# A change to a kernel

A Trainium2 kernel in raw Bass. Each change is traced through the code before it is run; then its result is given, and at the end why.

## The inputs

From the reference program:

~~~python
D_MODEL = 1024
BATCH = 1
SEQ = 256
DEPTH = 1
D_MIX = D_MODEL
CONV_WIDTH = D_MIX // 2
CONV_GROUPS = 8
CONV_K = 3
GLA_WIDTH = D_MIX - CONV_WIDTH
GLA_HEADS = 4
GLA_DV = GLA_WIDTH // GLA_HEADS
GLA_DK = GLA_DV // 2
GLA_RANK = 16
GLA_NORMALIZER = 16.0
GLA_CHUNK = 64
N_EXPERTS = 32
TOP_K = 4
D_FF = D_MODEL
SWIGLU_LIMIT = 7.0
SWIGLU_ALPHA = 1.702
MOE_BLOCK = 256
RMS_EPS = 1e-5
D_IN = 3 * CONV_WIDTH + 2 * GLA_HEADS * GLA_DK + 2 * GLA_WIDTH + GLA_RANK
kernel_name = "hybrid_conv_gla_moe_block"
_drawn_inputs = setup_inputs
def setup_inputs(seed: int = 0) -> dict:
    key = jax.random.key(seed)
    ks = jax.random.split(key, 17)
    f32 = jnp.float32
    def nrm(k, shape, scale):
        return jax.random.normal(k, shape, f32) * scale
    return {
        "x": nrm(ks[0], (BATCH, SEQ, D_MODEL), 1.0),
        "norm_mix_g": 1.0 + nrm(ks[1], (DEPTH, D_MODEL), 0.02),
        "w_in": nrm(ks[2], (DEPTH, D_MODEL, D_IN), D_MODEL ** -0.5),
        "conv_w": nrm(ks[3], (DEPTH, CONV_K, CONV_WIDTH), CONV_K ** -0.5),
        "w_gk_up": nrm(ks[4], (DEPTH, GLA_RANK, GLA_HEADS * GLA_DK), GLA_RANK ** -0.5),
        "b_gk_up": nrm(ks[5], (DEPTH, GLA_HEADS * GLA_DK), 0.1),
        "gla_norm_g": 1.0 + nrm(ks[6], (DEPTH, GLA_DV), 0.02),
        "w_out": nrm(ks[7], (DEPTH, D_MIX, D_MODEL), D_MIX ** -0.5),
        "norm_ffn_g": 1.0 + nrm(ks[8], (DEPTH, D_MODEL), 0.02),
        "w_router": nrm(ks[9], (DEPTH, D_MODEL, N_EXPERTS), D_MODEL ** -0.5),
        "b_router": nrm(ks[10], (DEPTH, N_EXPERTS), 0.01),
        "w_gate_up": nrm(ks[11], (DEPTH, N_EXPERTS, D_MODEL, 2 * D_FF), D_MODEL ** -0.5),
        "b_gate_up": nrm(ks[12], (DEPTH, N_EXPERTS, 2 * D_FF), 0.02),
        "w_down": nrm(ks[13], (DEPTH, N_EXPERTS, D_FF, D_MODEL), D_FF ** -0.5),
        "b_down": nrm(ks[14], (DEPTH, N_EXPERTS, D_MODEL), 0.02),
        "norm_final_g": 1.0 + nrm(ks[15], (D_MODEL,), 0.02),
    }
def setup_inputs(seed=0):
    import zlib
    import numpy as np
    out = dict(_drawn_inputs(seed))
    spreads = {}
    factors = {'gla_norm_g': 3.248,
     'b_router': 2.917,
     'b_gate_up': 6.225,
     'b_down': 7.204,
     'norm_final_g': 2.868}
    for name, (base, spread) in spreads.items():
        noise = np.random.default_rng([zlib.crc32(name.encode()), seed]).standard_normal(out[name].shape)
        drawn = base * np.exp(spread * noise) if base else spread * noise
        out[name] = jnp.asarray(drawn.astype(out[name].dtype))
    for name, factor in factors.items():
        out[name] = (out[name] * factor).astype(out[name].dtype)
    return out
~~~

## The kernel

This version passes the check below. Parts that the changes do not touch are left out, as marked.

~~~python
import numpy as np
import concourse.bass as bass
from concourse import mybir
from contextlib import ExitStack
P = 128
D = 1024
T = 256
TT = T // P
KT = D // P
CONV = 512
CT = CONV // P
TAPS = 3
HEADS = 4
DK = 64
DV = 128
PAIRS = HEADS // 2
CH = 64
NCH = T // CH
RANK = 16
QUAD = 32
# ... lines 21 to 33 left out
COL_BGK, COL_GLA, COL_CONV, COL_FFN = 0, 2, 3, 3 + TAPS * CT
NCOLS = COL_FFN + KT
FIRST_KS = ((0, 1), (1, 2), (2, 4), (4, KT))
GPAD = 64
CHUNK = 4096
SLOT_BYTES = 4 * CHUNK
RING = 12
BIG = 3.0e38
# ... lines 42 to 47 stand in the diff
ORDER = (FREE, 2, 3, 4, 5, 6, 7, 8, 9, 0, 1, 10)
IN_PARTS = {10: 2, 12: 4, 13: 2, 14: 2, 15: 2, 16: 2, 17: 2}
QUARTER = 256
BY_K = CHUNK // KT
# ... lines 52 to 60 left out
def mix_slot(m):
    return m % MIX_SLOTS
# ... lines 63 to 66 left out
LOAD_ORDER = load_order()
# ... lines 68 to 77 left out
        self.first, self.odd = first, odd
# ... lines 79 to 90 left out
    for g, (it, j) in enumerate(LOAD_ORDER):
# ... lines 92 to 106 left out
def build(nc, x, x_cols, cols_in, w_qk, w_in, w_gk_down, w_gk_up, w_out, w_router, b_router, w_expert, b_gate_up, w_down_last, b_down, norm_final_g, out):
# ... lines 108 to 117 left out
    with ctx:
        def sem(name):
            return ctx.enter_context(nc.semaphore(name))
        def at(name, shape, offset, dt=f32):
            return nc.alloc_sbuf_tensor_at(name, shape, dt, offset=LOW + offset)
        def row(names, offset, limit):
            made = []
            for name, shape, dt in names:
                made.append(at(name, shape, offset, dt))
                offset += -(-4 * int(np.prod(shape[1:])) // 32) * 32
            assert offset <= limit, (names[0][0], offset, limit)
            return made
        def slot_at(i):
            return KEPT + ORDER.index(i) * SLOT_BYTES
# ... lines 132 to 136 left out
        y_t = at("y_t", [P, KT, T], 8192)
# ... lines 138 to 161 left out
        br_bc, lg, left, ex = row((
            ("br_bc", [P, E], f32), ("lg", [P, TT, E], f32), ("left", [P, TT, E], f32),
            ("ex", [P, TT, E], f32)), 18432, 20480)
        gk, la, lb, e_neg, e_rem, k_rem, reset, wgk, gkl = row((
            ("gk", [P, PAIRS, T], f32), ("la", [P, PAIRS, T], f32), ("lb", [P, PAIRS, T], f32),
# ... lines 167 to 178 stand in the diff
        g_t, sil, conv, u_t = row((
            ("g_t", [P, HEADS, T], f32), ("sil", [P, HEADS, T], f32), ("conv", [P, CT, T], f32),
            ("u_t", [P, CT, T], f32)), slot_at(9), slot_end(9))
        junk = at("junk", [P, D], slot_at(9))
        diag = at("diag", [P, TT, P], slot_at(9) + 2 * 4096)
        g_h, u_pad, wr, wr_g, bc, parts_sb, ident4 = row((
# ... lines 185 to 188 left out
        h_t = g_h[:, GPAD:GPAD + KT * T].rearrange("p (k t) -> p k t", k=KT)
# ... lines 190 to 201 left out
        bank = [ctx.enter_context(nc.psum_tensor(f"bank{i}", [P, 512], f32)) for i in range(4)]
# ... lines 203 to 209 left out
        s_small = sem("small_loaded")
# ... lines 211 to 213 left out
        s_slot = [sem(f"slot{i}_loaded") for i in range(RING)]
# ... lines 215 to 218 left out
        s_v0 = sem("v_weights_first_half_loaded")
# ... lines 220 to 232 left out
        s_pj = sem("projected")
        s_pk = sem("v_kept")
        s_pkd = sem("projection_scaled")
# ... lines 236 to 241 stand in the diff
        s_cs = sem("log_sums_ready")
        s_ex = sem("decays_ready")
        s_dec = sem("decayed_ready")
        s_kt = sem("k_transposed")
        s_krow = sem("k_row_ready")
        s_kv = sem("kv_ready")
        s_st = sem("state_ready")
        s_sc = sem("scores_ready")
        s_sck = sem("scores_kept")
        s_mask = sem("scores_masked")
        s_o = sem("o_ready")
# ... lines 253 to 261 stand in the diff
        s_partk = sem("partial_logits_kept")
        s_id4 = sem("stacked_identity_ready")
        s_lg = sem("logits_ready")
# ... lines 265 to 311 left out
        s_fin = sem("out_ready_dve")
        s_fin1 = sem("out_ready_act")
        s_slot1x = sem("slot_table_ready")
# ... lines 315 to 328 stand in the diff
        @block.sync
        def _(sp):
            for i, (k0, k1) in enumerate(FIRST_KS):
                c = slice(GPAD + k0 * T if i else 0, GPAD + k1 * T)
                src = x_cols[P * c.start:P * c.stop].rearrange("(p n) -> p n", p=P)
                sp.dma_start(g_h[:, c], src).then_inc(s_xc[i], 16)
            sp.dma_start(wgk[:, :, :], w_gk_down.rearrange("p (k r) -> p k r", k=KT)).then_inc(s_small, 16)
            sp.dma_start(wgu[:, :, :], w_gk_up.rearrange("r (a p) -> r a p", p=P)).then_inc(s_small, 16)
            for t in range(TT):
                sp.dma_start(xs[:, t, :], x_v[:, t, :]).then_inc(s_x[t], 16)
            for c in range(1, MIX_CHUNKS):
                if c == MIX_SLOTS:
                    sp.dma_start(ring[FREE][:, :], w_expert[0, 0][:, 0:CHUNK]).then_inc(s_slot[FREE], 16)
                if c >= MIX_SLOTS:
                    sp.wait_ge(s_pj, PROJ.index((c - MIX_SLOTS, 1)) + 1)
                src = w_in[c - 1] if c < WO else w_out[c - WO]
                if c == VV:
                    h = slice(0, CHUNK // 2)
                    sp.dma_start(ring[mix_slot(VV)][:, h], src[:, h]).then_inc(s_v0, 16)
                    h = slice(CHUNK // 2, CHUNK)
                    sp.dma_start(ring[mix_slot(VV)][:, h], src[:, h]).then_inc(s_slot[mix_slot(VV)], 16)
                    continue
                sp.dma_start(ring[mix_slot(c)][:, :], src).then_inc(s_slot[mix_slot(c)], 16)
            def load(it, j, e, c=slice(0, CHUNK)):
                at_c = slice(j % 2 * CHUNK + c.start, j % 2 * CHUNK + c.stop)
                if isinstance(e, int):
                    src = w_expert[e, j // 2][:, at_c]
                else:
                    src = w_expert[ds(e, 1), j // 2, :, at_c].rearrange("e p n -> p (e n)")
                sp.dma_start(ring[expert_slot(it, j)][:, c], src).then_inc(s_slot[expert_slot(it, j)], 16)
            def load_loop():
                with sp.Fori(LOOP_FROM, LOOP_TO, 2) as first:
                    for odd in range(2):
                        for i in range(ITEM_CHUNKS // 2):
                            sp.wait_ge(s_used, first * ITEM_CHUNKS + (odd * ITEM_CHUNKS + 2 * i + 1 - RING + 1))
# ... lines 364 to 381 stand in the diff
                        sp.wait_ge(s_ygla, 2)
                    elif g == 7:
# ... lines 384 to 390 stand in the diff
                        sp.wait_ge(s_op, 4)
                    elif g == 11:
                        sp.wait_ge(s_lg, 2)
                    elif g not in IN_PARTS:
                        sp.wait_ge(s_used, g - RING + 1)
                    if g in IN_PARTS:
                        parts = IN_PARTS[g]
# ... lines 398 to 408 left out
                    elif (it, j) in PIECES:
                        ends = PIECES[it, j]
                        for p in range(len(ends) - 1):
                            c = slice(ends[p], ends[p + 1])
                            at_c = slice(j % 2 * CHUNK + ends[p], j % 2 * CHUNK + ends[p + 1])
                            src = w_down_last[j - 4][:, c] if (it, j // 4) == (E - 1, 1) else w_expert[it, j // 2][:, at_c]
                            sp.dma_start(ring[expert_slot(it, j)][:, c], src).then_inc(s_piece[it, j][p], 16)
# ... lines 416 to 438 left out
        def _(pool):
            steps = [0]
            def link(ins):
                steps[0] += 1
                ins.then_inc(s_pool, 1)
                pool.wait_ge(s_pool, steps[0])
# ... lines 445 to 455 left out
            pool.affine_select(out=reset[:, :, :], in_=reset[:, :, :], compare_op=ALU.is_gt, fill=0.0,
                               base=0, pattern=[[0, PAIRS * NCH], [1, CH]], channel_multiplier=0).then_inc(s_const, 1)
# ... lines 458 to 485 left out
        def _(act_e):
            act_e.preload_act_table_set("natural_log_exp_and_others")
            for i, (k0, k1) in enumerate(FIRST_KS):
                c = slice(k0 * HALF, k1 * HALF)
                src = w_qk[P * c.start:P * c.stop].rearrange("(p n) -> p n", p=P)
                act_e.dma_start(ring[mix_slot(QK)][:, c], src).then_inc(s_qk[i], 16)
            act_e.dma_start(cols[:, :], cols_in).then_inc(s_cols, 16)
# ... lines 493 to 496 left out
            def rsqrt(t, total, plus):
                roots[0] += 1
                c = slice(t, t + 1)
                act_e.activation(lnv[:, c], total, ACT.Ln, scale=1.0 / D, bias=plus).then_inc(s_lv, 1)
                act_e.wait_ge(s_lv, roots[0])
                act_e.activation(root[:, c], lnv[:, c], ACT.Exp, scale=-0.5).then_inc(s_rs, 1)
# ... lines 503 to 515 left out
            def keep_v(n):
                i = PROJ[n][1]
                act_e.wait_ge(s_pj, n + 1)
                act_e.activation(v_row[:, i, :], bank[n % 4][:, :], ACT.Copy, scale=rstd[:, i:i + 1]).then_inc(s_pk, 1)
            act_e.wait_ge(s_gkb, 1)
            act_e.activation(la[:, :, :], gk[:, :, :], ACT.Abs).then_inc(s_sp, 1)
            act_e.wait_ge(s_sp, 1)
            act_e.activation(lb[:, :, :], la[:, :, :], ACT.Exp, scale=-1.0).then_inc(s_sp, 1)
            act_e.wait_ge(s_sp, 2)
            act_e.activation(la[:, :, :], lb[:, :, :], ACT.Ln, bias=one_c[:, 0:1]).then_inc(s_ln, 1)
            keep_v(3)
            act_e.wait_ge(s_cs, 1)
            act_e.activation(e_pos[:, :, :], lb[:, :, :], ACT.Exp, scale=1.0 / NORMALIZER).then_inc(s_ex, 1)
# ... lines 529 to 540 stand in the diff
                act_e.activation(o, bank[5 + i][:, :].rearrange("p (a t) -> p a t", a=2), ACT.Ln,
# ... lines 542 to 547 stand in the diff
                act_e.copy(h_t[:, k0:k1, t * P:(t + 1) * P],
                           dst_bank[:, c0:c0 + (k1 - k0) * P].rearrange("p (a t) -> p a t", t=P)).then_inc(s_trA, 1)
            def square_part(i, c0, c1, junk):
                act_e.wait_ge(s_x2, 2 + i + 1)
# ... lines 552 to 559 left out
            act_e.copy(parts_sb[:, :], bank[4][:, P:2 * P]).then_inc(s_partk, 1)
# ... lines 561 to 569 left out
            act_e.activation(ex[:, :, :], ex[:, :, :], ACT.Exp).then_inc(s_le, 1)
            for f in range(2):
                act_e.wait_ge(s_xg, 1)
                act_e.copy(x_row[:, f * 256:(f + 1) * 256], bank[3][:, f * 256:(f + 1) * 256]).then_inc((s_xr_a, s_xr)[f], 1)
            act_e.preload_act_table_set("sigmoid_and_others")
            def keep_gathered(it):
                act_e.wait_ge(s_xg, it + 1)
                act_e.copy(x_row[:, :], bank[3][:, :]).then_inc(s_xr, 1)
            def keep_p_t(it):
                act_e.wait_ge(s_pt, it + 1)
                act_e.copy(p_t_of(it)[:, :], bank[3][:, 0:T]).then_inc(s_ptk, 1)
            def keep_gate_up(it, h):
                act_e.wait_ge(s_used, used_after(it, 2 * h + 1))
                act_e.copy(gu_sb[:, h, :], bank[h][:, :]).then_inc(s_guk, 1)
            def sigmoid(it, h):
                act_e.wait_ge(s_gl, it * 2 + (h + 1))
                act_e.activation(act_of(it)[:, 4 * h:4 * h + 4, :], gu_b[:, 0, :, :], ACT.Sigmoid, scale=ALPHA).then_inc(s_sig, 1)
            def keep_z(it):
                act_e.wait_ge(s_dn, it + 1)
                act_e.copy(z[:, :], bank[0][:, :]).then_inc(s_z, 1)
# ... lines 590 to 652 left out
            def scale(t, c0, c1):
                act_e.activation(y_out[:, t, c0:c1], y_out[:, t, c0:c1], ACT.Copy, scale=rstd[:, t:t + 1]).then_inc(s_fin1, 1)
# ... lines 655 to 661 left out
        def _(dve):
            steps = [0]
            def link(ins):
                steps[0] += 1
                ins.then_inc(s_dve, 1)
                dve.wait_ge(s_dve, steps[0])
            made = [0]
            def rstd_of(t, total, plus):
                c = slice(t, t + 1)
                dve.tensor_scalar(var[:, c], total, -0.5 / D, plus, ALU.mult, ALU.add).then_inc(s_rstd, 1)
# ... lines 672 to 676 left out
                dve.scalar_tensor_tensor(out=rstd[:, c], in0=tmp2[:, c], scalar=1.5, in1=root[:, c],
                                         op0=ALU.add, op1=ALU.mult).then_inc(s_rstd, 1)
                dve.wait_ge(s_rstd, made[0] + 3)
                made[0] += 3
            for i, (k0, k1) in enumerate(FIRST_KS):
                dve.wait_ge(s_xc[i], 16)
                for k in range(k0, k1):
                    dve.tensor_scalar(h_t[:, k, :], h_t[:, k, :], g_mix[:, k:k + 1], None, ALU.mult).then_inc(s_h, 1)
# ... lines 685 to 691 left out
            dve.tensor_copy(bc[:, :], bank[7][:, 0:T]).then_inc(s_bck, 1)
            dve.wait_ge(s_bck, 1)
            def twice(row):
                return row[:, :].rearrange("p (a t) -> p a t", a=1).broadcast_to([P, 2, T])
            def keep_scaled(n):
                what, i = PROJ[n]
                dve.wait_ge(s_pj, n + 1)
# ... lines 699 to 711 stand in the diff
            ins.then_inc(s_gkb, 1)
            dve.wait_ge(s_const, 2)
            dve.wait_ge(s_ln, 1)
            link(dve.scalar_tensor_tensor(out=lb[:, :, :], in0=gk[:, :, :], scalar=0.0, in1=la[:, :, :],
                                          op0=ALU.min, op1=ALU.subtract))
# ... lines 717 to 723 left out
            dve.tensor_tensor(gk_c, lb_c[:, :, CH - 1:CH].broadcast_to([P, PAIRS * NCH, CH]), lb_c,
                              ALU.subtract).then_inc(s_cs, 1)
            dve.wait_ge(s_pkd, 3)
            dve.wait_ge(s_ex, 1)
            dve.scalar_tensor_tensor(out=q_dec[:, :, :], in0=qk[:, 0, :, :], scalar=DK ** -0.5, in1=e_pos[:, :, :],
                                     op0=ALU.mult, op1=ALU.mult).then_inc(s_dec, 1)
            dve.wait_ge(s_ex, 2)
# ... lines 731 to 739 stand in the diff
                for c in range(2):
                    r = slice(CH * c, CH * (c + 1))
                    dve.tensor_copy(sc[r, :, b:HEADS:2, r], src[r, :, :, r]).then_inc(s_sck, 1)
            for n in range(NCH - 1):
                dve.wait_ge(s_kv, n + 1)
                kv = bank[(6, 7, 4)[n]][:, :].rearrange("p (a b v) -> p a b v", a=PAIRS, b=2)
                for b in range(2):
# ... lines 747 to 749 left out
                    else:
                        for a in range(PAIRS):
                            last = (n + 1) * CH - 1
                            ins = dve.scalar_tensor_tensor(out=state[r, n, a, b, :], in0=state[r, n - 1, a, b, :],
                                                           scalar=e_pos[r, a, last:last + 1], in1=kv[r, a, b, :],
                                                           op0=ALU.mult, op1=ALU.add)
                ins.then_inc(s_st, 1)
# ... lines 757 to 775 stand in the diff
                        src = u_pad[:, c, j:j + T]
                        if j == 0:
                            ins = dve.tensor_scalar(conv[:, c, :], src, w, None, ALU.mult)
                        else:
# ... lines 780 to 786 stand in the diff
                link(dve.tensor_tensor(o_r[:, r, :], bank[(7, 4)[i]][:, :].rearrange("p (a t) -> p a t", a=2),
# ... lines 788 to 797 stand in the diff
                              ALU.mult).then_inc(s_wr, 1)
            dve.tensor_reduce(ident4[:, :], ident[:, :].rearrange("p (c e) -> p e c", c=SPLITS), AX.X, ALU.add).then_inc(s_id4, 1)
            def add_out(n, t, c0, c1, src):
                dve.wait_ge(s_op, n + 1)
                dve.tensor_tensor(xs[:, t, c0:c1], xs[:, t, c0:c1], src, ALU.add).then_inc(s_x2, 1)
# ... lines 803 to 833 left out
            dve.tensor_copy(h_t[:, 6:8, P:T], bank[6][:, 2 * P:4 * P].rearrange("p (a t) -> p a t", a=2)).then_inc(s_trD, 1)
# ... lines 835 to 845 left out
            dve.tensor_tensor(gates[:, :, :], ex[:, :, :],
                              ngt[:, :].rearrange("p (t a) -> p t a", a=1).broadcast_to([P, TT, E]), ALU.mult).then_inc(s_gtk, 1)
# ... lines 848 to 857 left out
            def keep_turned(it):
                dve.wait_ge(s_xT, it + 1)
                g = cols[:, COL_FFN:COL_FFN + KT].rearrange("p (a f s) -> p a f s", a=2, s=1)
                dve.tensor_tensor(x_t_of(it)[:, :, :].rearrange("p (a f) s -> p a f s", a=2),
                                  bank[3][:, :].rearrange("p (f a s) -> p a f s", f=4, a=2),
                                  g.broadcast_to([P, 2, 4, SLOTS]), ALU.mult).then_inc(s_xt, 1)
# ... lines 864 to 941 left out
            def times_g(h, t, done):
                def part(x):
# ... lines 944 to 976 left out
            def mean_square(t):
                c = slice(t, t + 1)
                dve.wait_ge(s_sq, 3 + t)
                dve.tensor_scalar(var[:, c], ssh[:, 1, c], 1.0 / D, tmp2[:, c], ALU.mult, ALU.add).then_inc(s_tot, 1)
# ... lines 981 to 992 left out
        def _(pe):
            mm = nc.tensor.matmul
            pe.wait_ge(s_ones, 1)
# ... lines 996 to 1045 stand in the diff
                    pe.wait_ge(s_h, k + 1)
                    for m in ms:
                        ins = mm(bank[m // 2][:, m % 2 * T:(m % 2 + 1) * T], w[:, k, m * P:(m + 1) * P], h_t[:, k, :],
                                 start=k == 0 and m % 2 == 0, stop=k == KT - 1, skip_group_check=True)
                return ins
            for i, (k0, k1) in enumerate(FIRST_KS):
                pe.wait_ge(s_qk[i], 16)
                if k1 < KT:
                    project_qk(range(4), range(k0, k1))
# ... lines 1055 to 1080 stand in the diff
                for b in range(2):
                    h = 2 * a + b
                    ins = mm(bank[(6, 7, 4)[n]][DK * b:DK * (b + 1), h * DV:(h + 1) * DV],
                             k_row[r, n // 2, a * P + b * DK:a * P + (b + 1) * DK],
# ... lines 1085 to 1092 left out
            for b in range(2):
                if b == 1:
                    pe.wait_ge(s_st, 1)
                r = slice(DK * b, DK * (b + 1))
                for a in range(PAIRS):
                    for t in range(TT):
                        for c in range(2):
                            c0 = (a * TT + t) * P + c * CH
                            tokens = slice(t * P + c * CH, t * P + (c + 1) * CH)
# ... lines 1102 to 1109 stand in the diff
                    for t in range(TT):
                        h = 2 * a + b
                        c0 = a * T + t * P
                        mm(bank[(7, 4)[b]][:, c0:c0 + P], v_row[:, t, h * DV:(h + 1) * DV], sc[:, t, h, :],
                           start=a == 0 and t == 0, stop=False, skip_group_check=True)
            for a in range(PAIRS):
                for n in range(1, NCH):
                    for b in range(2):
                        r = slice(DK * b, DK * (b + 1))
                        c0 = a * T + n * CH
                        ins = mm(bank[(7, 4)[b]][:, c0:c0 + CH], state[r, n - 1, a, b, :], q_dec[r, a, n * CH:(n + 1) * CH],
# ... lines 1121 to 1134 stand in the diff
                    mm(bank[1][:, 0:P], ones[:, :], before[:, :], start=True, stop=True)
            def out_project(t, n, q, js, last):
                w = ring[mix_slot(WO + n)][:, :].rearrange("p (q k c) -> p q k c", q=2, k=KT)[:, q, :, :]
                if (t, n, q) == (0, 1, 0):
                    pe.wait_ge(s_slot[mix_slot(WO + 1)], 16 * 2)
                ks = list(range(CT, KT)) + list(range(CT))
# ... lines 1141 to 1147 stand in the diff
                             start=j == 0, stop=j == KT - 1)
                if last:
                    ins.then_inc(s_op, 1)
# ... lines 1151 to 1169 left out
            def sum_parts():
                pe.wait_ge(s_partk, 1)
                mm(bank[4][:, 0:E], parts_sb[:, :], ident4[:, :], start=True, stop=True).then_inc(s_lg, 1)
# ... lines 1173 to 1199 left out
            mm(bank[5][:, 0:E], before[:, :], chosen[:, 0, :], start=True, stop=True).then_inc(s_rk, 1)
# ... lines 1201 to 1321 left out
            def scatter(it):
                pe.wait_ge(s_z, number(it) + 1)
                first = isinstance(it, int) and it == 0
# ... lines 1325 to 1462 left out
def _lay_out(inputs):
# ... lines 1464 to 1467 left out
    qk = w[:, :, col0[QK]:col0[QK] + 512].reshape(P, CHUNK)
# ... lines 1469 to 1471 left out
    first = [np.concatenate([g_mix, columns[:, 0:FIRST_KS[0][1] * T]], axis=1)]
# ... lines 1473 to 1484 left out
    last = np.asarray(inputs["w_down"])[0, E - 1].reshape(KT, P, 2, 2, QUARTER)
# ... lines 1486 to 1508 left out
~~~

## The check

Each version is built for the chip and then run in the instruction-level simulator with its race detector on. The run must end, and the outputs must be finite and agree with the reference within bounds. A version can fail by a data race, a semaphore race, a deadlock, NaN or inf, wrong values, a read of memory that it has not written, or a refusal by the build. The simulator fills memory that was never written with NaN and refuses most reads of bytes that still belong to an earlier tile. The race detector takes semaphore waits and drains, with what follows from them, as order. Queue order serves between TensorE's matmuls and transposes, except in the row-tile case below; on another engine it does not order a compute instruction's write after an earlier compute instruction's read, whatever the distance. It also counts as data races, when nothing orders them, two engines on one PSUM bank and 32-partition quadrant, reads included; two matmuls from different row tiles of one tiling mode into one bank and quadrant; and two Pool instructions in which different Q7 cores both read or both write the same 16 partitions, the cores being counted from each operand's start partition. A wait on an engine's compute instruction covers its earlier compute instructions. Most reads of SBUF or PSUM bytes last written under another tensor's name are refused, padding included.

## Change 1, to the kernel above

~~~diff
--- before.py
+++ after.py
@@ -42,6 +42,8 @@
 MIX_CHUNKS = 8
 MIX_SLOTS = 6
 QK, VV, GG, UU, CC, BB, WO = range(7)
+BLOCKED = (GG, UU, CC, BB)
+PRODUCTS, SUMS, PARTS, QUADS = 7, 4, 4, 4
 ITEM_CHUNKS = 6
 HALF = 512
 FREE = 11
@@ -167,12 +169,15 @@
             ("e_neg", [P, PAIRS, T], f32), ("e_rem", [P, PAIRS, T], f32), ("k_rem", [P, PAIRS, T], f32),
             ("reset", [P, PAIRS * NCH, CH], f32), ("wgk", [P, KT, QUAD], f32), ("gkl", [P, T], f32)),
             slot_at(6), slot_end(6))
-        qk, k_dec, q_dec, e_pos, k_row, wgu, bc2 = row((
+        qk, k_dec, q_dec, e_pos, k_row, wgu = row((
             ("qk", [P, 2, PAIRS, T], f32), ("k_dec", [P, PAIRS, 2, T], f32), ("q_dec", [P, PAIRS, T], f32),
-            ("e_pos", [P, PAIRS, T], f32), ("k_row", [P, TT, PAIRS * P], f32), ("wgu", [P, PAIRS, P], f32), ("bc2", [P, T], f32)),
+            ("e_pos", [P, PAIRS, T], f32), ("k_row", [P, TT, PAIRS * P], f32), ("wgu", [P, PAIRS, P], f32)),
             slot_at(7), slot_end(7))
         o_r = qk[:, :, :, :].rearrange("p a b t -> p (a b) t")
         o_sq = k_dec[:, :, :, :].rearrange("p a b t -> p (a b) t")
+        h_sums = at("h_sums", [P, 4, 4, P], slot_at(6))
+        parts_of = at("parts_of", [P, PARTS, 2, P], slot_at(6) + 8192)
+        w_sum = at("w_sum", [P, 4, 2 * P], slot_at(6) + 12288)
         v_row, state, sc = row((
             ("v_row", [P, TT, HEADS * DV], f32), ("state", [P, NCH - 1, PAIRS, 2, DV], f32),
             ("sc", [P, TT, HEADS, P], f32)), slot_at(8), slot_end(8))
@@ -236,6 +241,12 @@
         s_diag = sem("rstd_diagonal_ready")
         s_bc = sem("rstd_spread")
         s_bck = sem("rstd_spread_kept")
+        s_prod = sem("block_product_ready")
+        s_sum = sem("weight_sum_ready")
+        s_hs = sem("h_half_scaled")
+        s_ts = sem("h_sum_ready")
+        s_part = sem("block_product_kept")
+        s_quad = sem("quadrant_ready")
         s_gk = sem("gk_ready")
         s_gkb = sem("gk_biased")
         s_ln = sem("softplus_ready")
@@ -253,9 +264,9 @@
         s_osq = sem("o_squared")
         s_ms = sem("o_mean_ready")
         s_or = sem("o_rsqrt_ready")
-        s_sg = sem("silu_exp_ready")
+        s_sg = sem("sigmoid_of_g_ready")
+        s_sil = sem("silu_ready")
         s_ygla = sem("y_gla_ready")
-        s_yconv = sem("y_conv_ready")
         s_op = sem("out_projected")
         s_x2 = sem("x2_ready")
         s_parts = sem("partial_logits_ready")
@@ -315,14 +326,20 @@
         s_out = sem("out_stored")
         s_dve = sem("dve_step")
         s_pool = sem("pool_step")
-        PROJ = [(QK, 0), (QK, 1), ("gk", 0), (VV, 0), (VV, 1), (GG, 0), (GG, 1),
-                (UU, 0), (UU, 1), (CC, 0), (CC, 1), (BB, 0), (BB, 1)]
+        PROJ = [(QK, 0), (QK, 1), ("gk", 0), (VV, 0), (VV, 1)]
         OUT_BANK = (5, 6, 1, 2, 7)
         TURN_BANK = ((0, 3), (0, 6))
         def two_tiles(n):
             return bank[n % 4][:, :].rearrange("p (a t) -> p a t", a=2)
         def chunk_view(c, k):
             return ring[mix_slot(c)][:, :].rearrange("p (k n) -> p k n", k=k)
+        def w_block(c, m, half):
+            return chunk_view(BLOCKED[c], KT)[:, 4 * half:4 * half + 4, 2 * P * m:2 * P * (m + 1)]
+        def h_block(half, t):
+            return h_t[:, 4 * half:4 * half + 4, t * P:(t + 1) * P]
+        def quad_of(x, m, t):
+            return x[:, 2 * m:2 * m + 2, t * P:(t + 1) * P]
+        acc_a, acc_b, acc_c, acc_d = (bank[i][:, 0:2 * P] for i in (1, 2, 3, 0))
         def weights(it, j):
             return ring[expert_slot(it, j)][:, :].rearrange("p (k a n) -> p k a n", k=4, a=2)
         block = ctx.enter_context(nc.Block())
@@ -364,18 +381,17 @@
                             sp.dma_start(ring_pair[odd * ITEM_CHUNKS // 2 + i][:, :],
                                          w_expert[ds(first + odd, 1), i].rearrange("e p n -> p (e n)")).then_inc(
                                              s_slot[signal_slot(InLoop(first, odd), 2 * i)], 16)
-            for g, (it, j) in enumerate(LOAD_ORDER):
+            for g in [0, 1, 2, 7, 3, 4, 5, 6] + list(range(8, len(LOAD_ORDER))):
+                it, j = LOAD_ORDER[g]
                 if it in PAIRED:
                     if g == LOOP_FROM * ITEM_CHUNKS:
                         load_loop()
                     continue
                 if g > 0:
                     if g < 5:
-                        sp.wait_ge(s_pj, PROJ.index((g + 1, 1)) + 1)
+                        sp.wait_ge(s_prod, PRODUCTS * g)
                     elif g == 5:
-                        sp.wait_ge(s_dec, 3)
-                        sp.wait_ge(s_ex, 3)
-                        sp.wait_ge(s_kt, 1)
+                        sp.wait_ge(s_quad, QUADS * len(BLOCKED))
                     elif g == 6:
                         sp.wait_ge(s_o, 2)
                         sp.wait_ge(s_ms, 2)
@@ -384,7 +400,7 @@
                         sp.wait_ge(s_o, 2)
                     elif g == 8:
                         sp.wait_ge(s_ygla, 2)
-                        sp.wait_ge(s_yconv, 2)
+                        sp.wait_ge(s_quad, QUADS * len(BLOCKED))
                     elif g == 9:
                         sp.wait_ge(s_op, 3)
                     elif g == 10:
@@ -529,12 +545,26 @@
             act_e.activation(e_neg[:, :, :], lb[:, :, :], ACT.Exp, scale=-1.0 / NORMALIZER).then_inc(s_ex, 1)
             act_e.activation(e_rem[:, :, :], gk[:, :, :], ACT.Exp, scale=1.0 / NORMALIZER).then_inc(s_ex, 1)
             keep_v(4)
-            act_e.wait_ge(s_pkd, 5)
-            act_e.activation(sil[:, :, :], g_t[:, :, :], ACT.Exp, scale=-1.0).then_inc(s_sg, 1)
+            def keep_part(c, p, product, src):
+                act_e.wait_ge(s_prod, PRODUCTS * c + product)
+                act_e.copy(parts_of[:, p, :, :], src.rearrange("p (a t) -> p a t", a=2)).then_inc(s_part, 1)
+            def keep_parts(c):
+                act_e.wait_ge(s_quad, QUADS * c)
+                keep_part(c, 0, 1, acc_a)
+                keep_part(c, 1, 3, acc_c)
+                keep_part(c, 2, 4, acc_d)
+                keep_part(c, 3, 5, acc_a)
+            keep_parts(0)
+            act_e.preload_act_table_set("sigmoid_and_others")
+            act_e.wait_ge(s_quad, QUADS)
+            act_e.activation(sil[:, :, :], g_t[:, :, :], ACT.Sigmoid).then_inc(s_sg, 1)
+            act_e.preload_act_table_set("natural_log_exp_and_others")
+            keep_parts(1)
             for i in range(2):
                 act_e.wait_ge(s_o, i + 1)
                 act_e.activation(o_sq[:, 2 * i:2 * i + 2, :], bank[(7, 4)[i]][:, :].rearrange("p (a t) -> p a t", a=2),
                                  ACT.Square).then_inc(s_osq, 1)
+            keep_parts(2)
             for i in range(2):
                 act_e.wait_ge(s_ms, i + 1)
                 o = o_r[:, 2 * i:2 * i + 2, :]
@@ -542,6 +572,7 @@
                                  scale=1.0 / DV, bias=eps_c[:, 0:1]).then_inc(s_ol, 1)
                 act_e.wait_ge(s_ol, i + 1)
                 act_e.activation(o, o, ACT.Exp, scale=-0.5).then_inc(s_or, 1)
+            keep_parts(3)
             def keep_x2(n, t, k0, k1, dst_bank):
                 act_e.wait_ge(s_tr, n + 1)
                 c0 = k0 % 4 * P
@@ -699,13 +730,49 @@
                 if what == "gk":
                     dve.tensor_tensor(gkl[:, :], bank[n % 4][:, 0:T], bc[:, :], ALU.mult).then_inc(s_pkd, 1)
                     return
-                if what == UU:
-                    dve.wait_ge(s_bck, 2)
-                dst = qk[:, i, :, :] if what == QK else {GG: g_t, UU: u_t}[what][:, 2 * i:2 * i + 2, :]
-                dve.tensor_tensor(dst, two_tiles(n), twice(bc2 if what == UU else bc), ALU.mult).then_inc(s_pkd, 1)
+                dve.tensor_tensor(qk[:, i, :, :], two_tiles(n), twice(bc), ALU.mult).then_inc(s_pkd, 1)
+            def scale_h(t):
+                dve.wait_ge(s_pj, PROJ.index((VV, t)) + 1)
+                c = slice(t * P, (t + 1) * P)
+                dve.tensor_tensor(h_t[:, :, c], h_t[:, :, c], bc[:, c].rearrange("p (k t) -> p k t", k=1).broadcast_to([P, KT, P]),
+                                  ALU.mult).then_inc(s_hs, 1)
+            def sum_1(c):
+                dve.wait_ge(s_slot[mix_slot(BLOCKED[c])], 16)
+                if c > 0:
+                    dve.wait_ge(s_prod, PRODUCTS * (c - 1) + 3)
+                dve.tensor_tensor(w_sum[:, :, :], w_block(c, 1, 0), w_block(c, 1, 1), ALU.add).then_inc(s_sum, 1)
+            def sum_3(c):
+                dve.tensor_tensor(w_block(c, 1, 0), w_block(c, 0, 0), w_block(c, 1, 0), ALU.subtract).then_inc(s_sum, 1)
+            def sum_2(c):
+                dve.wait_ge(s_sum, SUMS * c + 1)
+                dve.wait_ge(s_prod, PRODUCTS * c + 1)
+                dve.tensor_tensor(w_block(c, 0, 0), w_sum[:, :, :], w_block(c, 0, 0), ALU.subtract).then_inc(s_sum, 1)
+            def sum_4(c):
+                dve.wait_ge(s_sum, SUMS * c + 3)
+                dve.wait_ge(s_prod, PRODUCTS * c + 2)
+                dve.tensor_tensor(w_block(c, 0, 1), w_block(c, 0, 1), w_block(c, 0, 0), ALU.subtract).then_inc(s_sum, 1)
+            def quadrant(c, m, t, product, src, part):
+                dst = quad_of((g_t, u_t, u_pad[:, :, TAPS - 1:], y_t)[c], m, t)
+                dve.wait_ge(s_prod, PRODUCTS * c + product)
+                ins = dve.tensor_tensor(dst, src.rearrange("p (a t) -> p a t", a=2), parts_of[:, part, :, :], ALU.add)
+                if BLOCKED[c] in (CC, BB):
+                    link(ins)
+                    ins = dve.tensor_tensor(dst, dst, quad_of(u_t if BLOCKED[c] == CC else conv, m, t), ALU.mult)
+                ins.then_inc(s_quad, 1)
+            def quad_11(c):
+                dve.wait_ge(s_part, PARTS * c + 1)
+                quadrant(c, 0, 0, 2, acc_b, 0)
+            def quad_22(c):
+                dve.wait_ge(s_part, PARTS * c + 3)
+                link(dve.tensor_tensor(parts_of[:, 1, :, :], parts_of[:, 1, :, :], parts_of[:, 2, :, :], ALU.add))
+                quadrant(c, 1, 1, 5, acc_a, 1)
+            def quad_21(c):
+                dve.wait_ge(s_part, PARTS * c + 4)
+                quadrant(c, 1, 0, 6, acc_d, 3)
+            def quad_12(c):
+                quadrant(c, 0, 1, 7, acc_c, 3)
             for n in (2, 0, 1):
                 keep_scaled(n)
-            dve.tensor_tensor(bc2[:, :], bc[:, :], bc[:, :], ALU.mult).then_inc(s_bck, 1)
             dve.wait_ge(s_gk, 1)
             for a in range(PAIRS):
                 ins = dve.tensor_scalar(gk[:, a, :], bank[4][:, a * T:(a + 1) * T], cols[:, a:a + 1], None, ALU.add)
@@ -731,9 +798,27 @@
             dve.tensor_tensor(k_dec[:, :, 0, :], qk[:, 1, :, :], e_neg[:, :, :], ALU.mult).then_inc(s_dec, 1)
             dve.wait_ge(s_ex, 3)
             dve.tensor_tensor(k_rem[:, :, :], qk[:, 1, :, :], e_rem[:, :, :], ALU.mult).then_inc(s_dec, 1)
+            scale_h(0)
+            sum_1(0)
+            sum_3(0)
+            scale_h(1)
+            dve.wait_ge(s_hs, 2)
+            dve.tensor_tensor(h_sums[:, 0, :, :], h_block(0, 1), h_block(0, 0), ALU.subtract).then_inc(s_ts, 1)
+            dve.tensor_tensor(h_sums[:, 1, :, :], h_block(1, 1), h_block(0, 1), ALU.subtract).then_inc(s_ts, 1)
+            sum_2(0)
+            dve.wait_ge(s_ts, 1)
+            dve.tensor_tensor(h_sums[:, 2, :, :], h_block(1, 1), h_sums[:, 0, :, :], ALU.subtract).then_inc(s_ts, 1)
+            dve.wait_ge(s_ts, 3)
+            dve.tensor_tensor(h_sums[:, 3, :, :], h_block(1, 0), h_sums[:, 2, :, :], ALU.subtract).then_inc(s_ts, 1)
+            sum_4(0)
             dve.wait_ge(s_kt, 1)
             dve.tensor_copy(k_row[:, :, :].rearrange("p t n -> p (t n)"), bank[5][:, :]).then_inc(s_krow, 1)
-            keep_scaled(5)
+            quad_11(0)
+            sum_1(1)
+            quad_22(0)
+            quad_21(0)
+            sum_3(1)
+            quad_12(0)
             def keep_scores(b):
                 dve.wait_ge(s_sc, b + 1)
                 src = bank[5 + b][:, :].rearrange("p (a t c) -> p t a c", a=PAIRS, t=TT)
@@ -757,19 +842,19 @@
                 dve.wait_ge(s_st, n + 1)
             keep_scores(0)
             keep_scores(1)
-            keep_scaled(6)
+            sum_2(1)
+            sum_4(1)
+            quad_11(1)
+            sum_1(2)
             dve.wait_ge(s_sg, 1)
-            link(dve.tensor_scalar(sil[:, :, :], sil[:, :, :], 1.0, None, ALU.add))
-            link(dve.reciprocal(sil[:, :, :], sil[:, :, :]))
-            link(dve.tensor_tensor(sil[:, :, :], sil[:, :, :], g_t[:, :, :], ALU.mult))
-            link(dve.tensor_scalar(sil[:, :, :], sil[:, :, :], cols[:, COL_GLA:COL_GLA + 1], None, ALU.mult))
-            for n in (7, 8):
-                keep_scaled(n)
-            for i in range(2):
-                r = slice(2 * i, 2 * i + 2)
-                dve.wait_ge(s_pkd, 6 + i)
-                dve.wait_ge(s_pj, 10 + i)
-                link(dve.tensor_tensor(u_pad[:, r, TAPS - 1:], two_tiles(9 + i), u_t[:, r, :], ALU.mult))
+            dve.wait_ge(s_quad, QUADS)
+            dve.scalar_tensor_tensor(out=sil[:, :, :], in0=sil[:, :, :], scalar=cols[:, COL_GLA:COL_GLA + 1], in1=g_t[:, :, :],
+                                     op0=ALU.mult, op1=ALU.mult).then_inc(s_sil, 1)
+            sum_3(2)
+            quad_22(1)
+            quad_21(1)
+            quad_12(1)
+            def convolve(i):
                 for j in range(TAPS):
                     for c in range(2 * i, 2 * i + 2):
                         w = cols[:, COL_CONV + j * CT + c:COL_CONV + j * CT + c + 1]
@@ -780,7 +865,22 @@
                             ins = dve.scalar_tensor_tensor(out=conv[:, c, :], in0=src, scalar=w, in1=conv[:, c, :],
                                                            op0=ALU.mult, op1=ALU.add)
                     link(ins)
-                link(dve.tensor_tensor(conv[:, r, :], conv[:, r, :], twice(bc), ALU.mult))
+            sum_2(2)
+            sum_4(2)
+            dve.wait_ge(s_quad, 2 * QUADS)
+            quad_11(2)
+            sum_1(3)
+            sum_3(3)
+            quad_22(2)
+            quad_21(2)
+            dve.wait_ge(s_quad, 2 * QUADS + 3)
+            convolve(1)
+            quad_12(2)
+            dve.wait_ge(s_quad, 2 * QUADS + 4)
+            convolve(0)
+            sum_2(3)
+            sum_4(3)
+            dve.wait_ge(s_sil, 1)
             for i in range(2):
                 r = slice(2 * i, 2 * i + 2)
                 dve.wait_ge(s_or, i + 1)
@@ -788,10 +888,10 @@
                                        o_r[:, r, :], ALU.mult))
                 dve.tensor_tensor(y_t[:, CT + i:KT:2, :], o_r[:, r, :], sil[:, i:HEADS:2, :],
                                   ALU.mult).then_inc(s_ygla, 1)
-            for i in range(2):
-                r = slice(2 * i, 2 * i + 2)
-                dve.wait_ge(s_pj, 12 + i)
-                dve.tensor_tensor(y_t[:, r, :], two_tiles(11 + i), conv[:, r, :], ALU.mult).then_inc(s_yconv, 1)
+            quad_11(3)
+            quad_22(3)
+            quad_21(3)
+            quad_12(3)
             dve.wait_ge(s_late, 16 * 2)
             dve.tensor_tensor(wr_g[:, :, :], wr[:, :, :],
                               cols[:, COL_FFN:COL_FFN + KT].rearrange("p (k a) -> p k a", a=1).broadcast_to([P, KT, E]),
@@ -996,50 +1096,70 @@
             for _ in range(8):
                 mm(bank[7][:, 0:P], ones[:, :], ones[:, :], start=True, stop=True)
             pe.wait_ge(s_const, 1)
-            def project(n, ks=range(KT)):
-                what, i = PROJ[n]
-                dst = bank[n % 4]
-                if 0 not in ks:
-                    pass
-                elif n in (7, 8):
-                    pe.wait_ge(s_pk, n - 6)
-                elif n >= 4:
-                    pe.wait_ge(s_pkd, min(n - 2, 3) if n < 7 else n - 5)
-                if what == "gk":
-                    pe.wait_ge(s_small, 16 * 2)
-                    for r in range(KT * QUAD // P):
-                        for c in range(P // QUAD):
-                            k = r * (P // QUAD) + c
-                            ins = mm(dst[c * QUAD:(c + 1) * QUAD, 0:T], wgk[:, k, :], h_t[:, k, :],
-                                     start=r == 0, stop=r == KT * QUAD // P - 1)
+            def project_gk():
+                pe.wait_ge(s_small, 16 * 2)
+                for r in range(KT * QUAD // P):
+                    for c in range(P // QUAD):
+                        k = r * (P // QUAD) + c
+                        ins = mm(bank[2][c * QUAD:(c + 1) * QUAD, 0:T], wgk[:, k, :], h_t[:, k, :],
+                                 start=r == 0, stop=r == KT * QUAD // P - 1)
+                ins.then_inc(s_pj, 1)
+            def project_v(t, ks):
+                w = chunk_view(VV, KT)
+                for k in ks:
+                    if t == 0 and k == 0:
+                        pe.wait_ge(s_v0, 16)
+                    if t == 0 and k == KT // 2:
+                        pe.wait_ge(s_slot[mix_slot(VV)], 16)
+                    if t == 1 and k == 0:
+                        pe.wait_ge(s_pkd, 2)
+                    ins = mm(bank[(3, 0)[t]][:, :], h_t[:, k, t * P:(t + 1) * P], w[:, k, :], start=k == 0, stop=k == KT - 1)
+                if KT - 1 in ks:
                     ins.then_inc(s_pj, 1)
-                    return
-                if i == 0 and 0 in ks:
-                    if what == VV:
-                        pe.wait_ge(s_v0, 16)
-                    else:
-                        pe.wait_ge(s_slot[mix_slot(what)], 16)
-                w = chunk_view(what, KT)
-                if what == VV:
-                    for k in ks:
-                        if i == 0 and k == KT // 2:
-                            pe.wait_ge(s_slot[mix_slot(VV)], 16)
-                        ins = mm(dst[:, :], h_t[:, k, i * P:(i + 1) * P], w[:, k, :], start=k == 0, stop=k == KT - 1)
-                    if KT - 1 not in ks:
-                        return
+            def multiply(acc, w, h, first, last):
+                for m in range(2):
+                    for k in range(4):
+                        ins = mm(acc[:, m * P:(m + 1) * P], w[:, k, m * P:(m + 1) * P], h[:, k, :],
+                                 start=first and m == 0 and k == 0, stop=last and k == 3, skip_group_check=True)
+                ins.then_inc(s_prod, 1)
+            def project_blocked(c):
+                quads, parts, sums = QUADS * c, PARTS * c, SUMS * c
+                pe.wait_ge(s_slot[mix_slot(BLOCKED[c])], 16)
+                if c == 0:
+                    pe.wait_ge(s_pkd, 3)
+                    pe.wait_ge(s_hs, 1)
                 else:
-                    for m in range(2):
-                        for k in range(KT):
-                            if (m, k) == (1, KT // 2):
-                                if n == 6:
-                                    pe.wait_ge(s_pk, 2)
-                                elif n == 8:
-                                    pe.wait_ge(s_st, 3)
-                                elif n == 12:
-                                    pe.wait_ge(s_slot[mix_slot(WO)], 16)
-                            ins = mm(dst[:, m * T:(m + 1) * T], w[:, k, (2 * i + m) * P:(2 * i + m + 1) * P],
-                                     h_t[:, k, :], start=k == 0, stop=k == KT - 1)
-                ins.then_inc(s_pj, 1)
+                    pe.wait_ge(s_quad, quads - 2)
+                    pe.wait_ge(s_part, parts)
+                multiply(acc_a, w_block(c, 0, 0), h_block(0, 0), True, False)
+                multiply(acc_b, w_block(c, 0, 1), h_block(1, 0), True, True)
+                pe.wait_ge(s_sum, sums + 1)
+                if c == 0:
+                    pe.wait_ge(s_pk, 1)
+                    pe.wait_ge(s_ts, 1)
+                else:
+                    pe.wait_ge(s_quad, quads)
+                multiply(acc_c, w_sum, h_sums[:, 0, :, :], True, False)
+                pe.wait_ge(s_sum, sums + 2)
+                if c == 0:
+                    pe.wait_ge(s_pk, 2)
+                    pe.wait_ge(s_ts, 2)
+                multiply(acc_d, w_block(c, 1, 0), h_sums[:, 1, :, :], True, False)
+                pe.wait_ge(s_sum, sums + 3)
+                pe.wait_ge(s_part, parts + 1)
+                if c == 0:
+                    pe.wait_ge(s_ts, 3)
+                multiply(acc_a, w_block(c, 0, 0), h_sums[:, 2, :, :], False, True)
+                pe.wait_ge(s_part, parts + 3)
+                if c == 0:
+                    pe.wait_ge(s_ts, 4)
+                multiply(acc_d, w_block(c, 1, 1), h_sums[:, 3, :, :], False, True)
+                pe.wait_ge(s_sum, sums + 4)
+                if c == 1:
+                    pe.wait_ge(s_st, 3)
+                elif c == 3:
+                    pe.wait_ge(s_slot[mix_slot(WO)], 16)
+                multiply(acc_c, w_block(c, 0, 1), h_block(1, 1), False, True)
             def project_qk(ms, ks):
                 w = chunk_view(QK, KT)
                 for k in ks:
@@ -1055,26 +1175,25 @@
                 else:
                     project_qk((0, 1), range(k0, k1)).then_inc(s_pj, 1)
                     project_qk((2, 3), range(k0, k1)).then_inc(s_pj, 1)
-            project(2)
+            project_gk()
             pe.wait_ge(s_diag, 2)
             for t in range(TT):
                 ins = mm(bank[7][:, t * P:(t + 1) * P], ones[:, :], diag[:, t, :], start=True, stop=True)
             ins.then_inc(s_bc, 1)
-            project(3, range(2))
+            project_v(0, range(2))
             pe.wait_ge(s_pkd, 1)
             for a in range(PAIRS):
                 ins = mm(bank[4][:, a * T:(a + 1) * T], wgu[:, a, :], gkl[:, :], start=True, stop=True)
             ins.then_inc(s_gk, 1)
-            project(3, range(2, KT))
-            project(4)
+            project_v(0, range(2, KT))
+            project_v(1, range(KT))
             pe.wait_ge(s_dec, 3)
             for t in range(TT):
                 for a in range(PAIRS):
                     ins = nc.tensor.transpose(bank[5][:, (t * PAIRS + a) * P:(t * PAIRS + a + 1) * P],
                                               k_rem[:, a, t * P:(t + 1) * P], ident[:, :])
             ins.then_inc(s_kt, 1)
-            project(5)
-            project(6)
+            project_blocked(0)
             pe.wait_ge(s_krow, 1)
             def outer(n, a):
                 r = slice(CH * (n % 2), CH * (n % 2 + 1))
@@ -1102,8 +1221,7 @@
                             ins = mm(bank[5 + b][c * CH:(c + 1) * CH, c0:c0 + CH], k_dec[r, a, 0, tokens],
                                      q_dec[r, a, tokens], start=True, stop=True)
                 ins.then_inc(s_sc, 1)
-            project(7)
-            project(8)
+            project_blocked(1)
             pe.wait_ge(s_mask, 2)
             for b in range(2):
                 for a in range(PAIRS):
@@ -1121,14 +1239,12 @@
                                  start=False, stop=a == 1 and n == NCH - 1, skip_group_check=True)
                         if a == 1 and n == NCH - 1:
                             ins.then_inc(s_o, 1)
-            project(9)
-            project(10)
+            project_blocked(2)
             for i in range(2):
                 pe.wait_ge(s_osq, i + 1)
                 mm(bank[5 + i][:, :], ones[:, :], o_sq[:, 2 * i:2 * i + 2, :].rearrange("p a t -> p (a t)"),
                    start=True, stop=True).then_inc(s_ms, 1)
-            project(11)
-            project(12)
+            project_blocked(3)
             pe.wait_ge(s_ygla, 2)
             def idle(n):
                 for _ in range(n):
@@ -1141,7 +1257,9 @@
                 for j in js:
                     k = ks[j]
                     if t == 0 and n == 0 and k in (0, 2):
-                        pe.wait_ge(s_yconv, k // 2 + 1)
+                        pe.wait_ge(s_quad, QUADS * 3 + k + 1)
+                    if t == 1 and n == 0 and k == 0:
+                        pe.wait_ge(s_quad, QUADS * 4)
                     dst = bank[OUT_BANK[4 if (t, n, q) == (1, 1, 1) else 2 * t + n]]
                     c0 = 0 if (t, n) == (1, 1) else 256 * q
                     ins = mm(dst[:, c0:c0 + 256], y_t[:, k, t * P:(t + 1) * P], w[:, k, :],
~~~

### Trace

1. Hunks in order.
- Constants `PRODUCTS, SUMS, PARTS, QUADS = 7, 4, 4, 4` and `BLOCKED`.
- SBUF: `bc2` removed; `h_sums`, `parts_of` and `w_sum` placed over slot 6 at 0, 8192 and 12288.
- Semaphores: `s_prod`, `s_sum`, `s_hs`, `s_ts`, `s_part`, `s_quad`, `s_sil` added; `s_yconv` removed.
- `PROJ` cut to five entries; views `w_block`, `h_block`, `quad_of`; `acc_a..acc_d` are columns 0:256 of banks 1, 2, 3, 0.
- SP: expert loads reordered, with waits on `s_prod` and `s_quad`.
- ACT: `keep_part(s)`, and Sigmoid in place of Exp.
- DVE: `scale_h`, `sum_1..4`, `quadrant`, `quad_*`, `convolve`.
- PE: `project_gk`, `project_v`, `multiply`, `project_blocked`; output waits use `s_quad`.

2. Is the algebra right? Let A(m,half) be weight blocks and B(half,t) blocks of `h_t`. `w_sum` is S1=A21+A22; `sum_3` gives S3=A11-A21; `sum_2` gives S2=S1-A11; `sum_4` gives S4=A12-S2. `h_sums` holds T1=B12-B11, T3=B22-B12, T2=B22-T1 and B21-T2. Products: acc_a=P1, acc_b=A12·B21, acc_c=S1·T1, acc_d=S3·T3, then acc_a becomes U2=P1+S2·T2, acc_d adds A22·(B21-T2), acc_c adds S4·B22. The four quadrants, acc_b+P1, U2+S1T1+S3T3, acc_d+U2 and acc_c+U2, are the Winograd results for C11, C22, C21 and C12. Values are right.

3. Does the slot 6 overlay fit and is it free? `gk`, `la`, `lb`, `e_neg` are 2048 bytes each and fill 0..8192, under `h_sums` (4·4·128·4 = 8192). `e_rem` and `k_rem` fill 8192..12288, under `parts_of` (4·2·128·4 = 4096). `reset` 2048, `wgk` 1024 and `gkl` 1024 end at 16384, under `w_sum` (4·256·4 = 4096). Each is written under its new name before being read. `dve.wait_ge(s_ex, 3)` covers ACT's reads of `gk` and `lb`; PE's `dec 3` and the transposes precede product 1, which gates `parts_of`. `e_neg` is last read by DVE for `k_dec`; `dve.wait_ge(s_hs, 2)` covers it. The overlay closes.

4. Is `scale_h` ordered after the projections? `scale_h(0)` waits `s_pj` 4, the V product for t=0, in-order after QK and gk. Tile 1 columns wait for 5. `project_v(1)` reads only columns 128..255, disjoint from `scale_h(0)`. For c=0, product 1 needs `s_hs` 1; product 3 needs `s_ts` 1, which follows `s_hs` 2. This closes.

5. Are the accumulators reused safely by PE? For c=1, product 1 waits `s_quad` 2 and `s_part` 4: quad_11 (acc_b) and quad_22 (acc_a) are done. acc_c and acc_d wait `s_quad` 4. Within c, acc_a's second use waits `parts + 1`, acc_d's and acc_c's `parts + 3`. In `multiply`, `start` falls only on the first matmul of a bank, so the second half of the columns finds clear bits and overwrites, as the Trainium skill's PSUM page states. PE against readers closes.

6. Are the two readers of one bank kept apart? ACT runs, in order, `keep_part(c, 0, 1, acc_a)`, `(c, 1, 3, acc_c)`, `(c, 2, 4, acc_d)`, `(c, 3, 5, acc_a)`. The fourth copy waits only `s_prod >= 7c+5` and reads bank 1, columns 0:256, all partitions. DVE's `quad_22` has `dve.wait_ge(s_part, PARTS * c + 3)`, then, in `quadrant(c, 1, 1, 5, acc_a, 1)`, `dve.wait_ge(s_prod, PRODUCTS * c + product)`, that is 7c+5, and reads `acc_a`, the same bank 1.

7. For c=0: the fourth copy raises `s_part` to 4; `quad_22(0)` asks for 3. Once product 5 lands, `s_prod` = 5 releases both ACT's copy of bank 1 and DVE's add from bank 1. Could another line order them? `link` inside `quad_22` waits only on DVE's own `s_dve`. `sum_1(1)` before it asks `s_prod` 3. ACT's `keep_part` has no wait on `s_quad` beyond `QUADS * c` = 0. `quad_21` asks for `s_part` 4, but it comes after `quad_22`. Nothing orders the two, in either direction. The Trainium skill's PSUM page says ScalarE read against VectorE read on one bank × quadrant raises `PSUM_COLLISION`, and the check counts reads. The same holds for c=1, 2 and 3. This is a fault.

8. Other pairs: `quad_11` reads bank 2, which ACT never copies. For `quad_21`, acc_d's copy is third and `s_part` 4 covers it. For `quad_12`, acc_c's copy is second and already covered. Only acc_a is exposed.

9. In-place sums on DVE: `sum_1(0)` reads `w_block(0, 1, 0)`, columns 256:512 of k 0..3 of G's slot. The very next instruction, `sum_3(0)`, writes those bytes: `dve.tensor_tensor(w_block(c, 1, 0), w_block(c, 0, 0), w_block(c, 1, 0), ALU.subtract)`. `sum_3` contains no wait, and none stands between. The check says queue order on this engine does not order a write after an earlier read, so this is a second unordered pair. `sum_1(3)` and `sum_3(3)` are adjacent too. For c=1 the `link` in `quad_22(0)` falls between them and covers the read. For c=2 only `s_sg` and `s_quad` 4 stand between, and both complete without `sum_1(2)`.

10. Does `sum_2` overwrite A11 while `sum_3` reads it? `sum_2(0)` follows `wait_ge(s_hs, 2)`, which covers the earlier `sum_3(0)`. For c=2 and 3 the link in a `quad_22` covers it; for c=1 the state waits do. PE's read of A11 is covered by `7c+1`. This one closes.

11. Could a deadlock come earlier? Up to `sum_3(0)`, DVE needs `s_pj` 4 and the G load; PE's V product needs `s_pkd` 1, raised earlier by `keep_scaled(2)`. G is loaded at c=2, before any SP wait on `s_pj`. SP's later `s_pj` waits name only (QK,1) and (VV,1), still in `PROJ`. PE's product 2 needs no DVE result beyond `s_hs` 1. No cycle stands before the fault.

12. Output side: `out_project` waits `s_quad` 13 for k=0 and 15 for k=2 at t=0, matching the order 11, 22, 21, 12, and 16 for t=1. `convolve(1)` waits 11, after quads 22 and 21 of C. Correct.

13. Weighing: the values are right and the waits against PE hold. Two order faults remain. `sum_3(0)` writing what `sum_1(0)` reads is met first, independent of schedule. The ACT and DVE reads of bank 1 after product 5 come second and recur in all four blocks. Both are data races, so the forecast is a reported data race.

Verdict before the run: it fails with a data race (chance of passing: 6 in 100).

### Result

The version failed with a data race.

~~~text
PsumBankConflict: PSUM bank conflict (core 0): Activation READ(bank1) and the earlier DVE READ(bank1) both use PSUM bank 1, partitions 0-31, and nothing orders them: the earlier instruction is DVE instruction #44 and engine Activation is only synchronized with DVE instructions through #37.
Prior Instruction I-965 : DVE TensorTensor wait:S[block_product_ready]>=5 out=[dt.float32@g_t_131_set+640:[[1024, 128], [256, 2], [1, 128]]] in=[dt.float32@bank1_set:[[512, 128], [1, 256]], dt.float32@parts_of_126_set+256:[[1024, 128], [1, 256]]] op=AluOpType.add  update:S[quadrant_ready]++1
Current Instruction I-566 : ACT TensorCopy wait:S[block_product_ready]>=5 out=[dt.float32@parts_of_126_set+768:[[1024, 128], [1, 256]]] in=[dt.float32@bank1_set:[[512, 128], [1, 256]]]  update:S[block_product_kept]++1
~~~

## Trying a fix

Steps 6 and 7 found this: I-965 is `quad_22(0)` (`g_t` +640), I-566 the fourth copy (`parts_of` +768), both on bank 1 at `s_prod` 5. `quad_22` must wait for that copy. Step 9's unordered overwrite in `sum_3` gets its missing `s_sum` wait too.

~~~diff
--- before.py
+++ after.py
@@ -743,4 +743,5 @@
                 dve.tensor_tensor(w_sum[:, :, :], w_block(c, 1, 0), w_block(c, 1, 1), ALU.add).then_inc(s_sum, 1)
             def sum_3(c):
+                dve.wait_ge(s_sum, SUMS * c + 1)
                 dve.tensor_tensor(w_block(c, 1, 0), w_block(c, 0, 0), w_block(c, 1, 0), ALU.subtract).then_inc(s_sum, 1)
             def sum_2(c):
@@ -764,5 +765,5 @@
                 quadrant(c, 0, 0, 2, acc_b, 0)
             def quad_22(c):
-                dve.wait_ge(s_part, PARTS * c + 3)
+                dve.wait_ge(s_part, PARTS * c + 4)
                 link(dve.tensor_tensor(parts_of[:, 1, :, :], parts_of[:, 1, :, :], parts_of[:, 2, :, :], ALU.add))
                 quadrant(c, 1, 1, 5, acc_a, 1)
~~~

Count 4c+4 is raised by ACT's second bank 1 copy, so `quad_22` reads afterwards in every block. That copy needs only product 5, which `quad_22` awaits anyway, so no cycle arises. `sum_3` now follows `sum_1`, already issued on DVE. No space changes. The remaining risk is a hidden fault in left-out calls, chiefly when `out_project` first writes banks 1 and 2 for t=1. Chance of passing: 77 in 100.

The patched version passed the check.

The run confirms that both waits together clear the check and that no left-out call hides a second fault it reports. It was not run on a chip. The patch cures the bank 1 fault, giving up one overlap: the add of parts 1 and 2, which needs only count 4c+3, now also waits for the fourth copy. The `sum_3` wait was never tested alone. The forecast's risk about `out_project` was a guess at left-out calls.

## Why change 1 failed

The check's rule decides: two engines on one PSUM bank and quadrant need an order, reads included. A shared producer gives none between its readers. Before the change each entry of `PROJ` was read on one engine only: the V entries by `keep_v` on ACT, the others on DVE, by `keep_scaled` or, for C and B, by a multiply straight from `two_tiles`.

A chip could be harmed (not run): the Trainium skill's PSUM page measured ScalarE-read with VectorE-read raising `PSUM_COLLISION`, with wrong data, when the accesses overlap.

The trace in hindsight. The forecast of a data race was right. Steps 6, 7 and 8 decided it. Step 13 is not borne out in "`sum_3(0)` writing what `sum_1(0)` reads is met first": the reported pair is the bank 1 reads, though `sum_3(0)` stands earlier in DVE order. The check did not report step 9's pair, although `sum_1(0)` and `sum_3(0)` had both run by then. Step 3 names no last reader of `reset`, `wgk` or `gkl`, which lie under `w_sum`. The pass supports the algebra of step 2, the absence of deadlock in step 11 and the counts of step 12.

To carry over. When a change lets ScalarE and VectorE both read one PSUM bank in the same 32-partition quadrant, even at different columns, check that one read is ordered after the other's completion and not merely after the matmul both consume; reads against reads count.
